# Row statistics for the layer norm, the mixer norm and the PLE norm: partition sum, reciprocal root and spread over partitions reworked across TensorE, VectorE and GpSimd

A Trainium2 kernel in raw Bass, reviewed for correctness before it was run.

## The reference

~~~python
import jax, jax.numpy as jnp
from jax import lax
import numpy as np
D_MODEL = 2048
BATCH = 1
SEQ = 256
DEPTH = 2
DEC_BATCH = 8
DEC_SEQ = 1
PAST_LEN = 2048
PAGE_SIZE = 128
RET_HEADS = 8
RET_HEAD_DIM = 128
RET_WIDTH = RET_HEADS * RET_HEAD_DIM
CONV_CH = D_MODEL - RET_WIDTH
MIX_WIDTH = RET_WIDTH + CONV_CH
CONV_K = 31
P_DIM = 256
RET_CHUNK = 128
ROPE_BASE = 10000.0
EPS = 1e-6
IN_COLS = 4 * RET_WIDTH + 3 * CONV_CH
SPLITS = (RET_WIDTH, 2 * RET_WIDTH, 3 * RET_WIDTH, 4 * RET_WIDTH,
          4 * RET_WIDTH + CONV_CH, 4 * RET_WIDTH + 2 * CONV_CH)
kernel_name = "hymba_retention_conformer_step"
def _rms_norm(x, g):
    xf = x.astype(jnp.float32)
    y = xf * lax.rsqrt(jnp.mean(xf * xf, axis=-1, keepdims=True) + EPS)
    return (y * g.astype(jnp.float32)).astype(x.dtype)
def _layer_norm(x, g, b):
    xf = x.astype(jnp.float32)
    mu = jnp.mean(xf, axis=-1, keepdims=True)
    var = jnp.mean(jnp.square(xf - mu), axis=-1, keepdims=True)
    y = (xf - mu) * lax.rsqrt(var + EPS)
    return (y * g.astype(jnp.float32) + b.astype(jnp.float32)).astype(x.dtype)
def _rope(x, pos):
    half = RET_HEAD_DIM // 2
    inv = ROPE_BASE ** (-jnp.arange(half, dtype=jnp.float32) / half)
    ang = pos.astype(jnp.float32)[:, None] * inv[None, :]
    cos = jnp.cos(ang)[None, :, None, :]
    sin = jnp.sin(ang)[None, :, None, :]
    xf = x.astype(jnp.float32)
    x1, x2 = xf[..., :half], xf[..., half:]
    return jnp.concatenate([x1 * cos - x2 * sin, x1 * sin + x2 * cos], axis=-1)
def _log_gamma():
    return jnp.log1p(-jnp.exp2(-5.0 - jnp.arange(RET_HEADS, dtype=jnp.float32)))
def _retention_chunk(q, k, v, S, log_g):
    L = q.shape[2]
    idx = jnp.arange(L, dtype=jnp.float32)
    rel = idx[:, None] - idx[None, :]
    decay = jnp.where(rel >= 0, jnp.exp(log_g[:, None, None] * jnp.maximum(rel, 0.0)), 0.0)
    scores = jnp.einsum('bhid,bhjd->bhij', q, k) * decay[None]
    o_intra = jnp.einsum('bhij,bhjv->bhiv', scores, v)
    cross_decay = jnp.exp(log_g[:, None] * (idx[None, :] + 1.0))
    o_cross = jnp.einsum('bhid,bhdv->bhiv', q, S) * cross_decay[None, :, :, None]
    k_decay = jnp.exp(log_g[:, None] * (L - 1.0 - idx[None, :]))
    S_new = (jnp.exp(log_g * L)[None, :, None, None] * S
             + jnp.einsum('bhjd,bhjv->bhdv', k * k_decay[None, :, :, None], v))
    return o_intra + o_cross, S_new
def _retention(q, k, v, S0):
    B, H, L, _ = q.shape
    chunk = RET_CHUNK if L % RET_CHUNK == 0 else L
    nc = L // chunk
    log_g = _log_gamma()
    def blocks(t):
        return t.reshape(B, H, nc, chunk, t.shape[-1]).transpose(2, 0, 1, 3, 4)
    def step(S, qkv):
        qc, kc, vc = qkv
        o, S = _retention_chunk(qc, kc, vc, S, log_g)
        return S, o
    S, o = lax.scan(step, S0, (blocks(q), blocks(k), blocks(v)))
    o = o.transpose(1, 2, 0, 3, 4).reshape(B, H, L, RET_HEAD_DIM)
    return o, S
def _mixer(h, S0, buf0, pos, w_in, w_out, g_ret, w_dw, b_dw, g_cn, b_cn, w_pw2, b_pw2):
    Bsz, L, _ = h.shape
    z = h @ w_in
    q, k, v, g_r, a, b, g_c = jnp.split(z, SPLITS, axis=-1)
    heads = lambda t: t.reshape(Bsz, L, RET_HEADS, RET_HEAD_DIM)
    q = _rope(heads(q), pos)
    k = _rope(heads(k), pos) * (RET_HEAD_DIM ** -0.5)
    vf = heads(v).astype(jnp.float32)
    tr = lambda t: t.transpose(0, 2, 1, 3)
    o, S = _retention(tr(q), tr(k), tr(vf), S0.astype(jnp.float32))
    o = tr(o)
    mu = jnp.mean(o, axis=-1, keepdims=True)
    var = jnp.mean(jnp.square(o - mu), axis=-1, keepdims=True)
    o = ((o - mu) * lax.rsqrt(var + EPS)).reshape(Bsz, L, RET_WIDTH) * g_ret.astype(jnp.float32)
    ret_out = o.astype(h.dtype) * jax.nn.silu(g_r)
    u = a * jax.nn.sigmoid(b)
    full = jnp.concatenate([buf0.astype(u.dtype), u], axis=1)
    c = lax.conv_general_dilated(full, w_dw[:, None, :].astype(u.dtype), (1,), 'VALID',
                                 dimension_numbers=('NWC', 'WIO', 'NWC'),
                                 feature_group_count=CONV_CH) + b_dw
    c = jax.nn.silu(_layer_norm(c, g_cn, b_cn))
    c = c @ w_pw2 + b_pw2
    conv_out = c * jax.nn.silu(g_c)
    m = jnp.concatenate([ret_out, conv_out], axis=-1) @ w_out
    return m, S.astype(h.dtype), full[:, -(CONV_K - 1):]
def _trunk(x, p, S_all, buf_all, pos, w_in, w_out, g_ret, w_dw, b_dw, g_cn, b_cn,
           w_pw2, b_pw2, g_pre, g_post, w_ple, g_ple, w_ple_gate):
    new_S, new_buf = [], []
    for i in range(DEPTH):
        hn = _rms_norm(x, g_pre[i])
        m, S, buf = _mixer(hn, S_all[i], buf_all[i], pos, w_in[i], w_out[i], g_ret[i],
                           w_dw[i], b_dw[i], g_cn[i], b_cn[i], w_pw2[i], b_pw2[i])
        h = x + _rms_norm(m, g_post[i])
        e = _rms_norm(p[i] @ w_ple[i], g_ple[i])
        x = h + jax.nn.sigmoid(h @ w_ple_gate[i]) * e
        new_S.append(S)
        new_buf.append(buf)
    return x, jnp.stack(new_S), jnp.stack(new_buf)
def setup_inputs(seed: int = 0) -> dict:
    key = jax.random.key(seed)
    ks = jax.random.split(key, 24)
    f32 = jnp.float32
    nrm = lambda k, shape, s: jax.random.normal(k, shape, f32) * s
    gain = lambda k, shape: 1.0 + 0.02 * jax.random.normal(k, shape, f32)
    return {
        "x_prompt": nrm(ks[0], (BATCH, SEQ, D_MODEL), 1.0),
        "x_sample": nrm(ks[1], (DEC_BATCH, DEC_SEQ, D_MODEL), 1.0),
        "state_ret": nrm(ks[2], (DEPTH, DEC_BATCH, RET_HEADS, RET_HEAD_DIM, RET_HEAD_DIM), 0.05),
        "state_conv": nrm(ks[3], (DEPTH, DEC_BATCH, CONV_K - 1, CONV_CH), 0.5),
        "p_prompt": nrm(ks[4], (DEPTH, BATCH, SEQ, P_DIM), 1.0),
        "p_sample": nrm(ks[5], (DEPTH, DEC_BATCH, DEC_SEQ, P_DIM), 1.0),
        "w_in": nrm(ks[6], (DEPTH, D_MODEL, IN_COLS), D_MODEL ** -0.5),
        "w_out": nrm(ks[7], (DEPTH, MIX_WIDTH, D_MODEL), MIX_WIDTH ** -0.5),
        "g_ret": gain(ks[8], (DEPTH, RET_WIDTH)),
        "w_dw": nrm(ks[9], (DEPTH, CONV_K, CONV_CH), CONV_K ** -0.5),
        "b_dw": nrm(ks[10], (DEPTH, CONV_CH), 0.01),
        "g_cn": gain(ks[11], (DEPTH, CONV_CH)),
        "b_cn": nrm(ks[12], (DEPTH, CONV_CH), 0.01),
        "w_pw2": nrm(ks[13], (DEPTH, CONV_CH, CONV_CH), CONV_CH ** -0.5),
        "b_pw2": nrm(ks[14], (DEPTH, CONV_CH), 0.01),
        "g_pre": gain(ks[15], (DEPTH, D_MODEL)),
        "g_post": gain(ks[16], (DEPTH, D_MODEL)),
        "w_ple": nrm(ks[17], (DEPTH, P_DIM, D_MODEL), P_DIM ** -0.5),
        "g_ple": gain(ks[18], (DEPTH, D_MODEL)),
        "w_ple_gate": nrm(ks[19], (DEPTH, D_MODEL, D_MODEL), D_MODEL ** -0.5),
    }
def reference(x_prompt, x_sample, state_ret, state_conv, p_prompt, p_sample, w_in, w_out,
              g_ret, w_dw, b_dw, g_cn, b_cn, w_pw2, b_pw2, g_pre, g_post, w_ple, g_ple,
              w_ple_gate):
    weights = (w_in, w_out, g_ret, w_dw, b_dw, g_cn, b_cn, w_pw2, b_pw2,
               g_pre, g_post, w_ple, g_ple, w_ple_gate)
    Bp, Lp, _ = x_prompt.shape
    S0_p = jnp.zeros((DEPTH, Bp, RET_HEADS, RET_HEAD_DIM, RET_HEAD_DIM), x_prompt.dtype)
    buf0_p = jnp.zeros((DEPTH, Bp, CONV_K - 1, CONV_CH), x_prompt.dtype)
    pos_p = jnp.arange(Lp, dtype=jnp.int32)
    y_prompt, state_ret_prompt, state_conv_prompt = _trunk(
        x_prompt, p_prompt, S0_p, buf0_p, pos_p, *weights)
    Ls = x_sample.shape[1]
    pos_s = PAST_LEN + jnp.arange(Ls, dtype=jnp.int32)
    y_sample, state_ret_sample, state_conv_sample = _trunk(
        x_sample, p_sample, state_ret, state_conv, pos_s, *weights)
    return (y_prompt, y_sample, state_ret_prompt, state_conv_prompt,
            state_ret_sample, state_conv_sample)
_drawn_inputs = setup_inputs
def setup_inputs(seed=0):
    import zlib
    import numpy as np
    out = dict(_drawn_inputs(seed))
    spreads = {}
    factors = {'g_ret': 52.244,
     'b_dw': 4.937,
     'g_cn': 75.985,
     'b_cn': 151.718,
     'b_pw2': 103.993,
     'g_post': 8.339,
     'g_ple': 13.16}
    for name, (base, spread) in spreads.items():
        noise = np.random.default_rng([zlib.crc32(name.encode()), seed]).standard_normal(out[name].shape)
        drawn = base * np.exp(spread * noise) if base else spread * noise
        out[name] = __import__('jax').numpy.asarray(drawn.astype(out[name].dtype))
    for name, factor in factors.items():
        out[name] = (out[name] * factor).astype(out[name].dtype)
    return out
~~~

## The kernel before

This version passed the check below.

Parts that the change does not touch are left out, as marked.

~~~python
import numpy as np
import concourse.bass as bass
from concourse import mybir
from contextlib import ExitStack
F32 = mybir.dt.float32
F32R = mybir.dt.float32r
ACT = mybir.ActivationFunctionType
ALU = mybir.AluOpType
AX = mybir.AxisListType
P = 128
DEPTH, D_MODEL, SEQ, DEC, PAST = 2, 2048, 256, 8, 2048
HEADS, CONV, TAPS, P_DIM = 8, 1024, 31, 256
EPS = 1e-6
R = SEQ + DEC
KT = D_MODEL // P
CT = CONV // P
PT = P_DIM // P
PAD = TAPS - 1
UW = PAD + R
SLAB = KT * P
RING, RAW = 4, 2
T_C, T_H, T_G, T_W, T_O, T_OP, T_T, TILES = 0, 16, 48, 56, 64, 76, 96, 112
S_C, S_H, S_G, S_W, S_O, S_OP, S_T, SLABS = 0, 16, 48, 56, 60, 72, 80, 96
V_PRE, V_POST, V_PLE, V_RET, V_BDW, V_GCN, V_BCN, V_BPW, V_DW = 0, 16, 32, 48, 56, 64, 72, 80, 88
VW = V_DW + CT * TAPS
K_ID, K_TRI, K_COS, K_SIN = 0, P, 2 * P, 2 * P + R
K_KDEC = K_SIN + R
K_GI = K_KDEC + 2 * HEADS
K_GAM = K_GI + 3 * HEADS
K_END = K_GAM + HEADS
K_MASK = K_END + HEADS
KW = K_MASK + DEC
CONV_0, CONV_H0, CONV_C, CONV_1, CONV_2, CONV_3 = 12, 25, 20, 22, 13, 27
TAPS_DONE = CT * TAPS + 3 + 3 * 2 + 2 * 2 + 3 + 2
# ... lines 35 to 61 left out
M_DONE, E_DONE = 28, 32
# ... lines 63 to 68 left out
class Signals:
    def __init__(self, nc):
        self.vecs_in = nc.alloc_semaphore("vecs_in")
        self.consts_in = nc.alloc_semaphore("consts_in")
        self.x_in = [nc.alloc_semaphore(f"x_in_{g}") for g in range(4)]
        self.p_in = nc.alloc_semaphore("p_in")
        self.convstate_in = nc.alloc_semaphore("convstate_in")
        self.state_in = nc.alloc_semaphore("state_in")
        self.state_out = nc.alloc_semaphore("state_out")
        self.sprompt_out = nc.alloc_semaphore("sprompt_out")
        self.scp_out = nc.alloc_semaphore("scp_out")
        self.scs_out = nc.alloc_semaphore("scs_out")
        self.y_out = nc.alloc_semaphore("y_out")
        self.hi_ready = nc.alloc_semaphore("hi_ready")
        self.lo_ready = nc.alloc_semaphore("lo_ready")
        self.tile_done = nc.alloc_semaphore("tile_done")
        self.xhi_ready = nc.alloc_semaphore("xhi_ready")
        self.xin_ready = nc.alloc_semaphore("xin_ready")
        self.chi_ready = nc.alloc_semaphore("chi_ready")
        self.c_ready = nc.alloc_semaphore("c_ready")
        self.phi_ready = nc.alloc_semaphore("phi_ready")
        self.pin_ready = nc.alloc_semaphore("pin_ready")
        self.rhi_ready = nc.alloc_semaphore("rhi_ready")
        self.ret_ready = nc.alloc_semaphore("ret_ready")
        self.cohi_ready = nc.alloc_semaphore("cohi_ready")
        self.cout_ready = nc.alloc_semaphore("cout_ready")
        self.hhi_ready = nc.alloc_semaphore("hhi_ready")
        self.h_ready = nc.alloc_semaphore("h_ready")
        self.sq_ready = nc.alloc_semaphore("sq_ready")
        self.sq_used = nc.alloc_semaphore("sq_used")
        self.sum_done = nc.alloc_semaphore("sum_done")
        self.stat_scaled = nc.alloc_semaphore("stat_scaled")
        self.stat_rs = nc.alloc_semaphore("stat_rs")
        self.diag_ready = nc.alloc_semaphore("diag_ready")
        self.bcast_done = nc.alloc_semaphore("bcast_done")
        self.bcast_read = nc.alloc_semaphore("bcast_read")
        self.small_set = nc.alloc_semaphore("small_set")
        self.consts_set = nc.alloc_semaphore("consts_set")
        self.pad_set = nc.alloc_semaphore("pad_set")
        self.rfac_step = nc.alloc_semaphore("rfac_step")
        self.tanh_ready = nc.alloc_semaphore("tanh_ready")
        self.u_ready = nc.alloc_semaphore("u_ready")
        self.ust_ready = nc.alloc_semaphore("ust_ready")
        self.tap_done = nc.alloc_semaphore("tap_done")
        self.sconv_step = nc.alloc_semaphore("sconv_step")
        self.gc_ready = nc.alloc_semaphore("gc_ready")
        self.ln_summed = nc.alloc_semaphore("ln_summed")
        self.mean_done = nc.alloc_semaphore("mean_done")
        self.ln_centered = nc.alloc_semaphore("ln_centered")
        self.ln_squared = nc.alloc_semaphore("ln_squared")
        self.ln_scaled = nc.alloc_semaphore("ln_scaled")
        self.silu_ready = nc.alloc_semaphore("silu_ready")
        self.rope_step = nc.alloc_semaphore("rope_step")
        self.rope_done = nc.alloc_semaphore("rope_done")
        self.kv_ready = nc.alloc_semaphore("kv_ready")
        self.stack_hi_ready = nc.alloc_semaphore("stack_hi_ready")
        self.stack_in = nc.alloc_semaphore("stack_in")
        self.scores_done = nc.alloc_semaphore("scores_done")
        self.rows_ready = nc.alloc_semaphore("rows_ready")
        self.p_ready = nc.alloc_semaphore("p_ready")
        self.vbd_ready = nc.alloc_semaphore("vbd_ready")
        self.values_done = nc.alloc_semaphore("values_done")
        self.snew_ready = nc.alloc_semaphore("snew_ready")
        self.sprompt_ready = nc.alloc_semaphore("sprompt_ready")
        self.bn_done = nc.alloc_semaphore("bn_done")
        self.stat_ready = nc.alloc_semaphore("stat_ready")
        self.pool_step = nc.alloc_semaphore("pool_step")
        self.ret_rs = nc.alloc_semaphore("ret_rs")
        self.sample_out_done = nc.alloc_semaphore("sample_out_done")
        self.os_ready = nc.alloc_semaphore("os_ready")
        self.sample_rows_done = nc.alloc_semaphore("sample_rows_done")
        self.og_ready = nc.alloc_semaphore("og_ready")
        self.turn_done = nc.alloc_semaphore("turn_done")
        self.rt_ready = nc.alloc_semaphore("rt_ready")
        self.sg_ready = nc.alloc_semaphore("sg_ready")
        self.h_step = nc.alloc_semaphore("h_step")
        self.e_step = nc.alloc_semaphore("e_step")
        self.gate_step = nc.alloc_semaphore("gate_step")
        self.xnew = nc.alloc_semaphore("xnew")
def build(nc, ctx, x_t, p_t, s_ret, s_conv, vecs_d, consts_d, w_in, w_pw, w_out, w_ple, w_gate,
          y_t, sp_out, scp_out, ss_out, scs_out):
    sb_at = {}
    cursor = [(nc.sbuf_base + 31) // 32 * 32]
    def sb(name, shape, dt=F32, at=None):
        size = int(np.prod(shape[1:])) * 4
        where = cursor[0] if at is None else at
# ... lines 155 to 224 left out
    var_t, rs_t, sc_t, nb_t = (small[:, 124 + 4 * i:127 + 4 * i] for i in range(4))
    minus_half = sm("minus_half", 140, 3)
    mean_sc = sm("mean_sc", 144, 3)
    eps3, zero3 = sm("eps3", 148, 3), sm("zero3", 152, 3)
    held = sm("held", 156, 1)
    ps = [nc.alloc_psum_tensor(f"ps{i}", [P, 512], F32) for i in range(8)]
    accum = ps[0:2]
    ps_tr, ps_st, ps_p, ps_o, ps_s0, ps_s1 = ps[2:8]
    first_banks = [*accum, ps_o, accum[1]]
    ident = cst[:, K_ID:K_ID + P]
    tri = cst[:, K_TRI:K_TRI + P]
    s = Signals(nc)
    raw_in = [nc.alloc_semaphore("raw_even_in"), nc.alloc_semaphore("raw_odd_in")]
    acc_free = [nc.alloc_semaphore("acc_even_free"), nc.alloc_semaphore("acc_odd_free")]
    ST_X, ST_LN, ST_M, ST_E = range(4)
    def stat_at(l, k):
        return 4 * l + k + 1
    def spread_at(l, k):
        return 3 * l + {ST_X: 1, ST_M: 2, ST_E: 3}[k]
    def squares_at(l):
        return 4 + 3 * KT * l
    def vec(l, at, n=1):
        return vecs[:, l, bass.ds(at, n)]
    def wide(ap, shape):
        return ap.unsqueeze(1).to_broadcast(shape)
    def rows(t, tile, n=1):
        return t[:, :, :].rearrange("p k r -> p (k r)")[:, bass.ds(tile * R, n * R)]
    block = ctx.enter_context(nc.Block())
    @block.sync
# ... lines 254 to 295 left out
    def _(pe):
        def gemm(l, pair, bank, slab, slot, at, k_tiles, operands, k_wait=None, among={}, fresh=True):
            pe.wait_ge(acc_free[bank], bank_free_at(l, pair))
            if fresh:
# ... lines 300 to 310 left out
            mm.then_inc(s.tile_done, 1)
        in_a = lambda k: (a_hi[:, k, :], a_lo[:, k, :])
        in_b = lambda k: (b_hi[:, k, :], b_lo[:, k, :])
        in_c = lambda k: (c_hi[:, k, :], c_lo[:, k, :])
        mixed = lambda k: in_b(k) if k < HEADS else in_a(k - HEADS)
        in_p = lambda k: in_a(CT + k)
        def stat_sum(l, k, *bufs):
            for c, (r0, r1) in enumerate(((0, P), (P, 2 * P), (2 * P, R))):
                for buf in bufs:
                    mm = pe.matmul(ps_p[0:r1 - r0, c:c + 1], buf[:, r0:r1], ones[:, 0:1], start=buf is bufs[0],
                                   stop=buf is bufs[-1])
            mm.then_inc(s.sum_done, 1)
        def stat_bcast(l, k):
            pe.wait_ge(s.diag_ready, stat_at(l, k))
            pe.matmul(ps_p[:, 0:P], ones[:, :], diag[:, 0:P], start=True, stop=True)
            pe.matmul(ps_p[:, P:2 * P], ones[:, :], diag[:, P:2 * P], start=True, stop=True)
            pe.matmul(ps_p[:, 2 * P:R], ones[0:DEC, :], diag[0:DEC, 2 * P:R], start=True,
                      stop=True).then_inc(s.bcast_done, 1)
        def ret_scores(l, h):
            n = h + HEADS * l
            pe.wait_ge(s.stack_in, n + 1)
            pe.transpose(ps_tr[:, 0:P], vt[:, 0:P], ident)
            pe.transpose(ps_tr[:, P:2 * P], vt[:, P:2 * P], ident)
# ... lines 334 to 337 left out
            pe.transpose(ps_st[0:32, P:2 * P], cols[:, 32:64], ident)
            pe.matmul(ps_p[:, 0:2 * P], qk[:, 1, 0:P], qk[:, 0, 0:2 * P], start=True, stop=True)
            pe.matmul(ps_p[:, 2 * P:3 * P], qk[:, 1, P:2 * P], qk[:, 0, P:2 * P], start=True,
                      stop=True).then_inc(s.scores_done, 1)
        def ret_values(l, h):
            n = h + HEADS * l
# ... lines 344 to 354 left out
            pe.matmul(ps_s1[:, :], stack[:, 0:P], blocks[:, 4 * P:8 * P], start=True,
                      stop=True).then_inc(s.values_done, 1)
        def ret_samples(l, h):
            pe.wait_ge(s.snew_ready, h + (HEADS * l + 1))
# ... lines 359 to 361 left out
            mm.then_inc(s.sample_out_done, 1)
        def ret_sample_rows(l, h):
            pe.wait_ge(s.os_ready, h + (HEADS * l + 1))
            pe.transpose(ps_st[0:DEC, 3 * P:4 * P], os_t[:, :], ident).then_inc(s.sample_rows_done, 1)
        def ret_turn(l, h):
            pe.wait_ge(s.og_ready, h + (HEADS * l + 1))
            pe.transpose(ps_s0[:, 0:P], og[:, 0, :], ident)
# ... lines 369 to 388 left out
        def head(l, h, prev, turn):
            for j in range(4):
# ... lines 391 to 393 left out
                if prev and j == 3:
                    among = {6: lambda: ret_sample_rows(l, h - 1)}
                gemm(l, 2 * h + (T_H // 2 + j // 2), j % 2, 4 * h + (S_H + j), j, 0, KT, in_a, among=among)
                if prev and j < 3:
                    (ret_scores, ret_values, ret_samples)[j](l, h - 1)
        def sum_x():
            pe.wait_ge(s.sq_used, squares_at(l))
            if l:
                stat_sum(l, ST_X, acc[3 * l % 2])
            else:
                stat_sum(l, ST_X, *(e_buf[:, k, :] for k in range(4)))
        for l in range(DEPTH):
            if l == 0:
                pe.wait_ge(s.consts_set, 1)
            for j in range(4):
                gemm(l, j // 2, j % 2, S_C + j, j, 0, KT, in_a,
                     k_wait=(lambda k: pe.wait_ge(s.xin_ready, KT * l + k + 1)) if j == 0 else None,
                     among={4: sum_x, 14: lambda: stat_bcast(l,
                             ST_X)} if j == 1 and l else {13: sum_x} if j == 1 else {})
                if j == 1 and l == 0:
                    stat_bcast(l, ST_X)
            with pe.Fori(1, 4) as i:
                for j in range(4):
                    gemm(l, 2 * i + j // 2, j % 2, 4 * i + (S_C + j), j, 0, KT, in_a)
            pe.wait_ge(s.consts_in, 16)
            head(l, 0, False, False)
            head(l, 1, True, False)
            with pe.Fori(2, HEADS) as h:
                head(l, h, True, True)
            def mean_over_channels():
                pe.wait_ge(s.ln_summed, 2 * l + 1)
                pe.wait_ge(s.p_ready, HEADS * (l + 1))
                pe.matmul(ps_p[:, 0:R], ones_mean[:, :], acc[(3 * l + 1) % 2][:, :], start=True,
                          stop=True).then_inc(s.mean_done, 1)
            def variance_sum():
                pe.wait_ge(s.ln_centered, l + 1)
                pe.wait_ge(s.ln_summed, 2 * l + 2)
                stat_sum(l, ST_LN, acc[3 * l % 2])
            def variance_bcast():
                pe.wait_ge(s.stat_scaled, stat_at(l, ST_LN))
                stat_bcast(l, ST_LN)
            among = {0: {15: lambda: ret_turn(l, 6)}, 1: {9: mean_over_channels},
                     3: {1: variance_sum, 6: lambda: ret_sample_rows(l, 7)}, 4: {5: variance_bcast,
                             15: lambda: ret_turn(l, 7)}}
            for t in range(CT):
                gemm(l, (T_G + t) // 2, t % 2, S_G + t, t % 4, 0, KT, in_a, among=among.get(t, {}))
                if t < 3:
                    (ret_scores, ret_values, ret_samples)[t](l, 7)
            for j in range(4):
                for e in range(2):
                    gemm(l, (T_W + 2 * j) // 2, e % 2, S_W + j, j, e * CT * P, CT, in_c, fresh=e == 0,
                         k_wait=(lambda k: pe.wait_ge(s.c_ready,
                                                      3 * l + (1, 1, 2, 2, 3, 3, 3,
                                                              3)[k])) if j == 0 and e == 0 else None)
            pe.wait_ge(s.ln_scaled, 2 * l + 2)
            for j in range(4):
                gemm(l, T_O // 2 + j // 2, j % 2, S_O + j, j, 0, KT, mixed,
                     k_wait=(lambda k: pe.wait_ge(s.ret_ready, HEADS * l + k + 2) if k < HEADS
                             else pe.wait_ge(s.cout_ready, CT * l + k - HEADS + 1)) if j == 0 else None)
            with pe.Fori(1, 3) as i:
                for j in range(4):
                    gemm(l, 2 * i + (T_O // 2 + j // 2), j % 2, 4 * i + (S_O + j), j, 0, KT, mixed)
            pe.wait_ge(s.pin_ready, l + 1)
            for n, (kind, _, slab, e) in enumerate(out_and_ple()):
                if kind == "m":
                    gemm(l, (T_OP + n) // 2, n % 2, S_OP + slab, slab % 4, 0, KT, mixed)
                else:
                    gemm(l, (T_OP + n) // 2, n % 2, S_OP + slab, slab % 4, e * PT * P, PT, in_p, fresh=e == 0)
                if T_OP + n == T_O + M_DONE + 1:
                    pe.wait_ge(s.sq_used, squares_at(l) + M_DONE)
                    stat_sum(l, ST_M, acc[(3 * l + 1) % 2])
            stat_bcast(l, ST_M)
            def sum_e():
                pe.wait_ge(s.sq_used, squares_at(l) + E_DONE)
                pe.wait_ge(s.bcast_read, spread_at(l, ST_M))
                stat_sum(l, ST_E, acc[3 * l % 2])
            three_tiles(l, T_T, S_T, in_b, lambda k: pe.wait_ge(s.h_ready, 4 * l + k // 4 + 1),
                        {0: sum_e, 3: lambda: stat_bcast(l, ST_E)})
            gemm(l, T_T // 2 + 1, 1, S_T + 3, 3, 0, KT, in_b)
            with pe.Fori(1, 4) as i:
                for j in range(4):
                    gemm(l, 2 * i + (T_T // 2 + j // 2), j % 2, 4 * i + (S_T + j), j, 0, KT, in_b)
            pe.wait_ge(s.bcast_read, spread_at(l, ST_E))
    @block.scalar
    def _(act):
        def next_hi(l, body, slot, tile, cols=SLAB):
            act.wait_ge(raw_in[slot % RAW], body * 32 + 16 * (SLABS // 2 * l + 3 + slot // 2))
            act.wait_ge(s.tile_done, tile_done_at(l, tile))
            nc.scalar.activation(whi[:, slot, 0:cols], raw[:, slot % RAW, 0:cols], ACT.Copy).then_inc(s.hi_ready, 1)
        def square(n, side, src):
            act.wait_ge(s.sq_used, n - 1)
            nc.scalar.activation(sq[:, side, :], src, ACT.Square).then_inc(s.sq_ready, 1)
# ... lines 486 to 579 left out
        def channel_silu(l, c):
            act.wait_ge(s.ln_scaled, 2 * l + 1 + c // 4)
            nc.scalar.activation(c_buf[:, c, :], c_buf[:, c, :], ACT.Silu, bias=vec(l, V_BCN + c),
                                 scale=vec(l, V_GCN + c)).then_inc(s.silu_ready, 1)
# ... lines 584 to 603 left out
        for l in range(DEPTH):
# ... lines 605 to 607 left out
            else:
                act.wait_ge(s.sum_done, 1)
            act.dma_start(ust[:, :, 0:PAD, :], s_conv[P * l:P * l + P, :].rearrange("p (c k b) -> p c k b", c=CT,
                    k=PAD)).then_inc(s.convstate_in, 16)
# ... lines 612 to 665 left out
            act.wait_ge(s.sprompt_out, 16 * HEADS * (l + 1) + 1)
            def tile_out(n, side, dst, gain):
                act.wait_ge(s.tile_done, tile_done_at(l, n + T_O))
                square(n + squares_at(l), side, accum[side][:, 0:R])
                nc.scalar.activation(dst, accum[side][:, 0:R], ACT.Copy, scale=vec(l, gain)).then_inc(acc_free[side], 1)
            def out_body(i, cols=(SLAB,) * 4):
                for j in range(4):
# ... lines 673 to 727 left out
    def _(dve):
        v = nc.vector
        dw = lambda l, at: vecs[:, l, bass.ds(at + V_DW, 1)]
        def lo(l, body, slot, cols=SLAB):
            dve.wait_ge(s.hi_ready, body * 4 + (SLABS * l + slot + 1))
            v.tensor_tensor(wlo[:, slot, 0:cols], raw[:, slot % RAW, 0:cols], whi[:, slot, 0:cols].bitcast(F32),
                            ALU.subtract).then_inc(s.lo_ready, 1)
        def x_lo(l, t):
            dve.wait_ge(s.xhi_ready, t + (KT * l + 1))
            v.scalar_tensor_tensor(rows(a_lo, t), rows(x, t), vec(l, t + V_PRE), rows(a_hi, t).bitcast(F32),
                                   ALU.mult, ALU.subtract).then_inc(s.xin_ready, 1)
        def stat_scale(l, k, width):
            dve.wait_ge(s.sum_done, stat_at(l, k))
            v.tensor_scalar(st[:, 0:2], ps_p[:, 0:2], 1.0 / width, EPS, ALU.mult, ALU.add)
            v.tensor_scalar(st[0:DEC, 2:3], ps_p[0:DEC, 2:3], 1.0 / width, EPS, ALU.mult,
                            ALU.add).then_inc(s.stat_scaled, 1)
        def stat_diag(l, k):
            dve.wait_ge(s.stat_rs, stat_at(l, k))
            v.tensor_scalar(diag[:, 0:P], ident, rs[:, 0:1], None, ALU.mult)
            v.tensor_scalar(diag[:, P:2 * P], ident, rs[:, 1:2], None, ALU.mult)
            v.tensor_scalar(diag[0:DEC, 2 * P:R], cst[0:DEC, K_ID:K_ID + DEC], rs[0:DEC, 2:3], None,
                            ALU.mult).then_inc(s.diag_ready, 1)
        def stat_read(l, k, dst, by=1.0):
            dve.wait_ge(s.bcast_done, stat_at(l, k))
            v.tensor_scalar(dst[:, :], ps_p[:, 0:R], by, None, ALU.mult).then_inc(s.bcast_read, 1)
        def factors(l):
            at = 6 * l
            dve.wait_ge(s.bcast_read, spread_at(l, ST_X))
            v.tensor_tensor(r2, rs[:, 0:2], rs[:, 0:2], ALU.mult).then_inc(s.rfac_step, 1)
            v.tensor_copy(rx3[:, 0:2], rs[:, 0:2]).then_inc(s.rfac_step, 1)
            v.tensor_copy(rs8[:, 0, :], r_x[:, SEQ:R]).then_inc(s.rfac_step, 1)
            v.tensor_scalar(rs8[:, 1, :], r_x[:, SEQ:R], P ** -0.5, None, ALU.mult).then_inc(s.rfac_step, 1)
            dve.wait_ge(s.rfac_step, at + 4)
            v.tensor_tensor(kk, cst[:, K_KDEC:K_KDEC + 16].rearrange("p (h c) -> p h c", c=2),
                            wide(r2, [P, HEADS, 2]), ALU.mult)
            v.tensor_tensor(gi, cst[:, K_GI:K_GI + 24].rearrange("p (h c) -> p h c", c=3), wide(rx3, [P, HEADS, 3]),
                            ALU.mult).then_inc(s.rfac_step, 1)
            dve.wait_ge(s.rfac_step, at + 5)
            v.tensor_tensor(g2, gi, gi, ALU.mult).then_inc(s.rfac_step, 1)
        def conv_b(l, ct, first=False):
            dve.wait_ge(s.tile_done, tile_done_at(l, 2 * ct))
            v.tensor_tensor(tmp[0][:, :], accum[0][:, 0:R], r_x[:, :], ALU.mult).then_inc(acc_free[0], 1)
        def conv_a(l, ct, first=False):
            dve.wait_ge(s.tile_done, tile_done_at(l, 2 * ct + 1))
# ... lines 772 to 780 left out
        def taps(l, done, ct, k0, k1, first, last):
# ... lines 782 to 784 left out
            for m in range(first, last):
                src = u_flat[:, bass.ds(ct * UW + (k0 + m), SEQ)]
                w = dw(l, ct * TAPS + (k0 + m))
                if m == 0 and k0 == 0:
                    dve.wait_ge(s.u_ready, ct + (CT * l + 1))
                    v.tensor_scalar(even, src, w, vec(l, ct + V_BDW), ALU.mult, ALU.add).then_inc(s.tap_done, 1)
                elif m == 0:
                    dve.wait_ge(s.tap_done, done)
                    v.scalar_tensor_tensor(even, src, w, even, ALU.mult, ALU.add).then_inc(s.tap_done, 1)
                elif m == 1:
                    dve.wait_ge(s.tap_done, done + 1)
                    v.tensor_scalar(odd, src, w, None, ALU.mult).then_inc(s.tap_done, 1)
                else:
                    out = odd if m % 2 else even
                    dve.wait_ge(s.tap_done, done + (m - 1))
                    v.scalar_tensor_tensor(out, src, w, out, ALU.mult, ALU.add).then_inc(s.tap_done, 1)
            if last == k1 - k0:
                dve.wait_ge(s.tap_done, done + (k1 - k0))
                v.tensor_tensor(even, even, odd, ALU.add).then_inc(s.tap_done, 1)
        def sample_products(l, half):
            if half == 0:
# ... lines 806 to 814 left out
        def sample_sums(l, half):
            dve.wait_ge(s.sconv_step, 5 * l + 2 * half + 1)
            n = CT // 2 * DEC
            v.tensor_reduce(r_t[:, half * n:half * n + n], sprod[:, :, :, :].rearrange("p c b k -> p (c b) k"), AX.X,
                            ALU.add).then_inc(s.sconv_step, 1)
            if half:
                dve.wait_ge(s.sconv_step, 5 * l + 4)
                bias = vecs[:, l, V_BDW:V_BDW + CT].unsqueeze(2).to_broadcast([P, CT, DEC])
                v.tensor_tensor(c_buf[:, :, SEQ:R], r_t[:, 0:CT * DEC].rearrange("p (c b) -> p c b", c=CT), bias,
                                ALU.add).then_inc(s.sconv_step, 1)
        def ret_scores(l, h):
            dve.wait_ge(s.scores_done, h + HEADS * l)
# ... lines 827 to 831 left out
        def ret_state(l, h):
# ... lines 833 to 837 left out
            v.scalar_tensor_tensor(s_new[:, 4 * P:8 * P], s_new[:, 4 * P:8 * P], gamma, ps_s1[:, :], ALU.mult,
                                   ALU.add).then_inc(s.snew_ready, 1)
            v.bn_stats(bn[:, 0:6], ps_o[:, 0:P])
            v.bn_stats(bn[:, 6:12], ps_o[:, P:2 * P]).then_inc(s.bn_done, 1)
# ... lines 842 to 861 left out
        def head(l, h, prev, turn, beside):
# ... lines 863 to 877 left out
            dve.wait_ge(s.rope_step, 2 * n + 2)
            v.tensor_tensor(qk[:, :, :], zs[:, :, :], zw[:, :, :], ALU.add).then_inc(s.rope_done, 1)
            beside[1]()
            if turn:
# ... lines 882 to 887 left out
            v.tensor_tensor(qks[:, :, :], qk[:, :, SEQ:R], rs8, ALU.mult)
            v.tensor_tensor(vs[:, :], vt[:, SEQ:R], r_x[:, SEQ:R], ALU.mult).then_inc(s.kv_ready, 1)
            beside[2]()
            dve.wait_ge(s.stack_hi_ready, n + 1)
# ... lines 892 to 900 left out
            dve.wait_ge(s.sg_ready, n + 1)
            v.tensor_tensor(gz[:, :], accum[1][:, 0:R], r_x[:, :], ALU.mult).then_inc(acc_free[1], 1)
            lo(l, body, 3)
        def parts(l, segments):
# ... lines 905 to 913 left out
        dve.wait_ge(s.small_set, 1)
        v.memset(st[:, 2:3], 1.0).then_inc(acc_free[0], 1)
        v.memset(eps3, EPS)
        v.memset(minus_half, -0.5).then_inc(acc_free[1], 1)
        v.memset(rx3[:, 2:3], 1.0).then_inc(s.rt_ready, 1)
        v.memset(ones[:, :], 1.0).then_inc(s.sg_ready, 1)
        v.memset(ones_mean[:, :], 1.0 / CONV).then_inc(s.consts_set, 1)
        v.memset(r_x[:, 0:1], 0.0).then_inc(s.gc_ready, 1)
        v.memset(r_t[:, 0:1], 0.0).then_inc(s.sprompt_out, 1)
        v.memset(r_t[:, 1:2], 0.0).then_inc(s.sq_used, 1)
        v.memset(r_t[:, 2:3], 0.0).then_inc(s.ret_ready, 1)
        dve.wait_ge(s.gc_ready, 1)
        dve.wait_ge(s.vecs_in, 16)
# ... lines 927 to 932 left out
        for g in range(1, 4):
            dve.wait_ge(s.sq_ready, g + 1)
            dve.wait_ge(s.sq_used, g)
            v.tensor_tensor(e_buf[:, 0:4, :], e_buf[:, 0:4, :], e_buf[:, 4 * g:4 * g + 4, :],
                            ALU.add).then_inc(s.sq_used, 1)
        lo(0, 0, 2)
        dve.wait_ge(s.consts_in, 16)
        for l in range(DEPTH):
            last = l == DEPTH - 1
            v.memset(u_buf[:, :, 0:PAD], 0.0).then_inc(s.pad_set, 1)
            dve.wait_ge(s.pad_set, l + 1)
            stat_scale(l, ST_X, D_MODEL)
            stat_diag(l, ST_X)
            stat_read(l, ST_X, r_x)
            dve.wait_ge(s.bcast_read, spread_at(l, ST_X))
            for j in range(4):
                (conv_b, conv_a)[j % 2](l, j // 2, j == 1 and l == 0)
                if j == 0:
                    lo(l, 0, 3)
                lo(l, 1, j)
                if j == 1:
                    factors(l)
                if j % 2:
                    conv_u(l, j // 2)
# ... lines 957 to 987 left out
            assert at[0] == TAPS_DONE
            def channel_sum(src, dst):
                v.tensor_reduce(dst[:, :], src[:, :, :].rearrange("p c r -> p r c"), AX.X,
                                ALU.add).then_inc(s.ln_summed, 1)
            def gate_in(t):
                dve.wait_ge(s.tile_done, tile_done_at(l, T_G + t))
# ... lines 994 to 999 left out
            dve.wait_ge(s.sconv_step, 5 * (l + 1))
            channel_sum(c_buf, acc[(3 * l + 1) % 2])
            gate_in(0)
            ret_scores(l, 8)
            dve.wait_ge(s.mean_done, l + 1)
            v.tensor_tensor(c_buf[:, :, :], c_buf[:, :, :], wide(ps_p[:, 0:R], [P, CT, R]),
                            ALU.subtract).then_inc(s.ln_centered, 1)
            lo(l, 13, 0)
            ret_lo(l, 7)
            gate_in(1)
            ret_state(l, 8)
            dve.wait_ge(s.ln_squared, l + 1)
            channel_sum(ln_sq, acc[3 * l % 2])
            lo(l, 13, 1)
            gate_in(2)
            stat_scale(l, ST_LN, CONV)
            lo(l, 13, 2)
            stat_diag(l, ST_LN)
            ret_stats(l, 8)
            gate_in(3)
            lo(l, 13, 3)
            dve.wait_ge(s.bcast_done, stat_at(l, ST_LN))
            for half in range(2):
                part = c_buf[:, 4 * half:4 * half + 4, :]
                v.tensor_tensor(part, part, wide(ps_p[:, 0:R], [P, 4, R]), ALU.mult).then_inc(s.ln_scaled, 1)
            def c_low(part, c0, c1):
                dve.wait_ge(s.chi_ready, 3 * l + part + 1)
                v.tensor_tensor(c_lo[:, c0:c1, :], c_buf[:, c0:c1, :], c_hi[:, c0:c1, :].bitcast(F32),
                                ALU.subtract).then_inc(s.c_ready, 1)
            gate_in(4)
            ret_gate(l, 8)
            lo(l, 14, 0)
            gate_in(5)
            ret_lo(l, 8)
# ... lines 1034 to 1041 left out
            for j in range(4):
                for e in range(2):
                    c = 2 * j + e
                    dve.wait_ge(s.tile_done, tile_done_at(l, T_W + c))
                    v.scalar_tensor_tensor(gc_buf[:, c, :], accum[e][:, 0:R], vec(l, V_BPW + c), gc_buf[:, c, :],
                                           ALU.add, ALU.mult).then_inc(acc_free[e], 1)
                    if e == 0 and j:
                        lo(l, 15, j - 1)
# ... lines 1050 to 1059 left out
            lo(l, 15, 3)
            with dve.Fori(0, 2) as i:
                for j in range(4):
                    lo(l, 16 + i, j)
            for body in (18, 19):
                for j in range(4):
                    lo(l, body, j, (SLAB, 4 * PT * P)[j % 2])
            lo(l, 20, 0)
            lo(l, 20, 1)
            stat_scale(l, ST_M, D_MODEL)
            stat_diag(l, ST_M)
            stat_read(l, ST_M, r_t)
            dve.wait_ge(s.bcast_read, spread_at(l, ST_M))
            dve.wait_ge(acc_free[1], read_out_at(l, (T_O + M_DONE) // 2 - 1))
            group = lambda t, g: t[:, 4 * g:4 * g + 4, :]
            def scale_m(g):
                v.tensor_tensor(group(m_buf, g), group(m_buf, g), wide(r_t[:, :], [P, 4, R]),
                                ALU.mult).then_inc(s.h_step, 1)
            def add_m(g, behind):
                dve.wait_ge(s.h_step, 8 * l + behind)
                v.tensor_tensor(group(x, g), group(x, g), group(m_buf, g), ALU.add).then_inc(s.h_step, 1)
            def h_lo(g):
                dve.wait_ge(s.hhi_ready, 4 * l + g + 1)
# ... lines 1083 to 1102 left out
            def gate_add(t, side):
                dve.wait_ge(s.gate_step, t + (KT * l + 1))
                v.tensor_tensor(rows(x, t), rows(x, t), tmp[2 + side][:, :], ALU.add).then_inc(s.xnew, 1)
            def gate_tiles(i, last_body=False):
                e = rows(e_buf, 4 * i, 4).rearrange("p (k r) -> p k r", k=4)
                v.tensor_tensor(e, e, wide(r_t[:, :], [P, 4, R]), ALU.mult).then_inc(s.e_step, 1)
                dve.wait_ge(s.e_step, i + (4 * l + 1))
                for j in range(4):
                    t = 4 * i + j
                    gate_mul(t, 2 * i + j // 2, j % 2)
                    gate_add(t, j % 2)
                    if not last and (not isinstance(i, int) or t):
                        x_lo(l + 1, t - 1)
                    if not last_body or (j < 2 and not last):
                        lo(l, 21 + i, j)
            stat_scale(l, ST_E, D_MODEL)
            stat_diag(l, ST_E)
            stat_read(l, ST_E, r_t, 0.5)
            dve.wait_ge(s.bcast_read, spread_at(l, ST_E))
            gate_tiles(0)
            with dve.Fori(1, 3) as i:
                gate_tiles(i)
            gate_tiles(3, last_body=True)
            if not last:
                x_lo(l + 1, KT - 1)
                lo(l + 1, 0, 2)
    @block.gpsimd
    def _(pool):
        def add_square(n, buf, first):
            pool.wait_ge(s.sq_ready, n + 1)
            pool.wait_ge(s.sq_used, n)
            if first:
                nc.gpsimd.tensor_copy(buf[:, :], sq[:, n % 2, :]).then_inc(s.sq_used, 1)
            else:
                nc.gpsimd.tensor_tensor(buf[:, :], buf[:, :], sq[:, n % 2, :], ALU.add).then_inc(s.sq_used, 1)
        def root(l, k):
            pool.wait_ge(s.stat_scaled, stat_at(l, k))
            nc.gpsimd.tensor_tensor(rs, st, minus_half, ALU.pow).then_inc(s.stat_rs, 1)
        def ret_root(l, h):
            n = h + HEADS * l
            at = 5 * n
            pool.wait_ge(s.stat_ready, n + 1)
            g2_h = small[:, bass.ds(h * 3 + 56, 3)]
            gi_h = small[:, bass.ds(h * 3 + 32, 3)]
            nc.gpsimd.tensor_tensor(var_t, mv[:, :, 1], g2_h, ALU.mult).then_inc(s.pool_step, 1)
            pool.wait_ge(s.pool_step, at + 1)
            nc.gpsimd.tensor_tensor(var_t, var_t, eps3, ALU.add).then_inc(s.pool_step, 1)
            pool.wait_ge(s.pool_step, at + 2)
            nc.gpsimd.tensor_tensor(rs_t, var_t, minus_half, ALU.pow).then_inc(s.pool_step, 1)
            pool.wait_ge(s.pool_step, at + 3)
            nc.gpsimd.tensor_tensor(sc_t, rs_t, gi_h, ALU.mult).then_inc(s.pool_step, 1)
            pool.wait_ge(s.pool_step, at + 4)
            nc.gpsimd.tensor_tensor(mean_sc, mv[:, :, 0], sc_t, ALU.mult).then_inc(s.pool_step, 1)
            pool.wait_ge(s.pool_step, at + 5)
            nc.gpsimd.tensor_tensor(nb_t, zero3, mean_sc, ALU.subtract).then_inc(s.ret_rs, 1)
        for l in range(DEPTH):
            root(l, ST_X)
# ... lines 1160 to 1163 left out
            pool.wait_ge(s.mean_done, l + 1)
            pool.wait_ge(s.sum_done, stat_at(l, ST_LN))
            m_sum, e_sum = acc[(3 * l + 1) % 2], acc[3 * l % 2]
            for n in range(T_OP - T_O):
# ... lines 1168 to 1176 left out
def kernel(x_prompt, x_sample, state_ret, state_conv, p_prompt, p_sample, w_in, w_out, g_ret, w_dw,
# ... lines 1178 to 1221 left out
    args = [nc.dram_tensor(k, w.shape, F32, kind="ExternalInput").ap() for k, w in ins.items()]
    args += [nc.dram_tensor(k, shape, F32, kind="ExternalOutput").ap() for k, shape in outs.items()]
# ... lines 1224 to 1233 left out
~~~

## The change

For three of the four norms in a layer, the sum over partitions and its spread to all partitions become one matmul with an all-ones stationary operand, which leaves the total for every token on every partition of `ps_p`. VectorE scales it and adds epsilon into `diag`, and GpSimd raises the whole tile to the power -1/2 into `r_t`, which the later multiplies read. This removes the diagonal matrices and the second matmul round for those norms, and the copy out of PSUM for the mixer norm and the PLE norm. The norm on `x` keeps the old path, because the per-token column form in `rs` is still needed, so the spread semaphores now count once per layer.

~~~diff
--- before.py
+++ after.py
@@ -238,10 +238,10 @@
     acc_free = [nc.alloc_semaphore("acc_even_free"), nc.alloc_semaphore("acc_odd_free")]
     ST_X, ST_LN, ST_M, ST_E = range(4)
     def stat_at(l, k):
         return 4 * l + k + 1
-    def spread_at(l, k):
-        return 3 * l + {ST_X: 1, ST_M: 2, ST_E: 3}[k]
+    def spread_at(l):
+        return l + 1
     def squares_at(l):
         return 4 + 3 * KT * l
     def vec(l, at, n=1):
         return vecs[:, l, bass.ds(at, n)]
@@ -319,10 +319,12 @@
                 for buf in bufs:
                     mm = pe.matmul(ps_p[0:r1 - r0, c:c + 1], buf[:, r0:r1], ones[:, 0:1], start=buf is bufs[0],
                                    stop=buf is bufs[-1])
             mm.then_inc(s.sum_done, 1)
-        def stat_bcast(l, k):
-            pe.wait_ge(s.diag_ready, stat_at(l, k))
+        def stat_everywhere(buf):
+            pe.matmul(ps_p[:, 0:R], ones[:, :], buf[:, :], start=True, stop=True).then_inc(s.sum_done, 1)
+        def stat_bcast(l):
+            pe.wait_ge(s.diag_ready, spread_at(l))
             pe.matmul(ps_p[:, 0:P], ones[:, :], diag[:, 0:P], start=True, stop=True)
             pe.matmul(ps_p[:, P:2 * P], ones[:, :], diag[:, P:2 * P], start=True, stop=True)
             pe.matmul(ps_p[:, 2 * P:R], ones[0:DEC, :], diag[0:DEC, 2 * P:R], start=True,
                       stop=True).then_inc(s.bcast_done, 1)
@@ -407,12 +409,11 @@
                 pe.wait_ge(s.consts_set, 1)
             for j in range(4):
                 gemm(l, j // 2, j % 2, S_C + j, j, 0, KT, in_a,
                      k_wait=(lambda k: pe.wait_ge(s.xin_ready, KT * l + k + 1)) if j == 0 else None,
-                     among={4: sum_x, 14: lambda: stat_bcast(l,
-                             ST_X)} if j == 1 and l else {13: sum_x} if j == 1 else {})
+                     among={4: sum_x, 14: lambda: stat_bcast(l)} if j == 1 and l else {13: sum_x} if j == 1 else {})
                 if j == 1 and l == 0:
-                    stat_bcast(l, ST_X)
+                    stat_bcast(l)
             with pe.Fori(1, 4) as i:
                 for j in range(4):
                     gemm(l, 2 * i + j // 2, j % 2, 4 * i + (S_C + j), j, 0, KT, in_a)
             pe.wait_ge(s.consts_in, 16)
@@ -427,15 +428,11 @@
                           stop=True).then_inc(s.mean_done, 1)
             def variance_sum():
                 pe.wait_ge(s.ln_centered, l + 1)
                 pe.wait_ge(s.ln_summed, 2 * l + 2)
-                stat_sum(l, ST_LN, acc[3 * l % 2])
-            def variance_bcast():
-                pe.wait_ge(s.stat_scaled, stat_at(l, ST_LN))
-                stat_bcast(l, ST_LN)
+                stat_everywhere(acc[3 * l % 2])
             among = {0: {15: lambda: ret_turn(l, 6)}, 1: {9: mean_over_channels},
-                     3: {1: variance_sum, 6: lambda: ret_sample_rows(l, 7)}, 4: {5: variance_bcast,
-                             15: lambda: ret_turn(l, 7)}}
+                     3: {1: variance_sum, 6: lambda: ret_sample_rows(l, 7)}, 4: {15: lambda: ret_turn(l, 7)}}
             for t in range(CT):
                 gemm(l, (T_G + t) // 2, t % 2, S_G + t, t % 4, 0, KT, in_a, among=among.get(t, {}))
                 if t < 3:
                     (ret_scores, ret_values, ret_samples)[t](l, 7)
@@ -460,21 +457,20 @@
                 else:
                     gemm(l, (T_OP + n) // 2, n % 2, S_OP + slab, slab % 4, e * PT * P, PT, in_p, fresh=e == 0)
                 if T_OP + n == T_O + M_DONE + 1:
                     pe.wait_ge(s.sq_used, squares_at(l) + M_DONE)
-                    stat_sum(l, ST_M, acc[(3 * l + 1) % 2])
-            stat_bcast(l, ST_M)
+                    stat_everywhere(acc[(3 * l + 1) % 2])
             def sum_e():
                 pe.wait_ge(s.sq_used, squares_at(l) + E_DONE)
-                pe.wait_ge(s.bcast_read, spread_at(l, ST_M))
-                stat_sum(l, ST_E, acc[3 * l % 2])
+                pe.wait_ge(s.stat_scaled, stat_at(l, ST_M))
+                stat_everywhere(acc[3 * l % 2])
             three_tiles(l, T_T, S_T, in_b, lambda k: pe.wait_ge(s.h_ready, 4 * l + k // 4 + 1),
-                        {0: sum_e, 3: lambda: stat_bcast(l, ST_E)})
+                        {0: sum_e})
             gemm(l, T_T // 2 + 1, 1, S_T + 3, 3, 0, KT, in_b)
             with pe.Fori(1, 4) as i:
                 for j in range(4):
                     gemm(l, 2 * i + (T_T // 2 + j // 2), j % 2, 4 * i + (S_T + j), j, 0, KT, in_b)
-            pe.wait_ge(s.bcast_read, spread_at(l, ST_E))
+            pe.wait_ge(s.stat_scaled, stat_at(l, ST_E))
     @block.scalar
     def _(act):
         def next_hi(l, body, slot, tile, cols=SLAB):
             act.wait_ge(raw_in[slot % RAW], body * 32 + 16 * (SLABS // 2 * l + 3 + slot // 2))
@@ -740,20 +736,24 @@
             dve.wait_ge(s.sum_done, stat_at(l, k))
             v.tensor_scalar(st[:, 0:2], ps_p[:, 0:2], 1.0 / width, EPS, ALU.mult, ALU.add)
             v.tensor_scalar(st[0:DEC, 2:3], ps_p[0:DEC, 2:3], 1.0 / width, EPS, ALU.mult,
                             ALU.add).then_inc(s.stat_scaled, 1)
-        def stat_diag(l, k):
-            dve.wait_ge(s.stat_rs, stat_at(l, k))
+        def stat_wide(l, k, by):
+            width = CONV if k == ST_LN else D_MODEL
+            dve.wait_ge(s.sum_done, stat_at(l, k))
+            v.tensor_scalar(diag[:, :], ps_p[:, 0:R], by / width, by * EPS, ALU.mult, ALU.add).then_inc(s.stat_scaled, 1)
+        def stat_diag(l):
+            dve.wait_ge(s.stat_rs, stat_at(l, ST_X))
             v.tensor_scalar(diag[:, 0:P], ident, rs[:, 0:1], None, ALU.mult)
             v.tensor_scalar(diag[:, P:2 * P], ident, rs[:, 1:2], None, ALU.mult)
             v.tensor_scalar(diag[0:DEC, 2 * P:R], cst[0:DEC, K_ID:K_ID + DEC], rs[0:DEC, 2:3], None,
                             ALU.mult).then_inc(s.diag_ready, 1)
-        def stat_read(l, k, dst, by=1.0):
-            dve.wait_ge(s.bcast_done, stat_at(l, k))
-            v.tensor_scalar(dst[:, :], ps_p[:, 0:R], by, None, ALU.mult).then_inc(s.bcast_read, 1)
+        def stat_read(l, dst):
+            dve.wait_ge(s.bcast_done, spread_at(l))
+            v.tensor_copy(dst[:, :], ps_p[:, 0:R]).then_inc(s.bcast_read, 1)
         def factors(l):
             at = 6 * l
-            dve.wait_ge(s.bcast_read, spread_at(l, ST_X))
+            dve.wait_ge(s.bcast_read, spread_at(l))
             v.tensor_tensor(r2, rs[:, 0:2], rs[:, 0:2], ALU.mult).then_inc(s.rfac_step, 1)
             v.tensor_copy(rx3[:, 0:2], rs[:, 0:2]).then_inc(s.rfac_step, 1)
             v.tensor_copy(rs8[:, 0, :], r_x[:, SEQ:R]).then_inc(s.rfac_step, 1)
             v.tensor_scalar(rs8[:, 1, :], r_x[:, SEQ:R], P ** -0.5, None, ALU.mult).then_inc(s.rfac_step, 1)
@@ -941,11 +941,11 @@
             last = l == DEPTH - 1
             v.memset(u_buf[:, :, 0:PAD], 0.0).then_inc(s.pad_set, 1)
             dve.wait_ge(s.pad_set, l + 1)
             stat_scale(l, ST_X, D_MODEL)
-            stat_diag(l, ST_X)
-            stat_read(l, ST_X, r_x)
-            dve.wait_ge(s.bcast_read, spread_at(l, ST_X))
+            stat_diag(l)
+            stat_read(l, r_x)
+            dve.wait_ge(s.bcast_read, spread_at(l))
             for j in range(4):
                 (conv_b, conv_a)[j % 2](l, j // 2, j == 1 and l == 0)
                 if j == 0:
                     lo(l, 0, 3)
@@ -1011,18 +1011,17 @@
             dve.wait_ge(s.ln_squared, l + 1)
             channel_sum(ln_sq, acc[3 * l % 2])
             lo(l, 13, 1)
             gate_in(2)
-            stat_scale(l, ST_LN, CONV)
+            stat_wide(l, ST_LN, 1.0)
             lo(l, 13, 2)
-            stat_diag(l, ST_LN)
             ret_stats(l, 8)
             gate_in(3)
             lo(l, 13, 3)
-            dve.wait_ge(s.bcast_done, stat_at(l, ST_LN))
+            dve.wait_ge(s.stat_rs, stat_at(l, ST_LN))
             for half in range(2):
                 part = c_buf[:, 4 * half:4 * half + 4, :]
-                v.tensor_tensor(part, part, wide(ps_p[:, 0:R], [P, 4, R]), ALU.mult).then_inc(s.ln_scaled, 1)
+                v.tensor_tensor(part, part, wide(r_t[:, :], [P, 4, R]), ALU.mult).then_inc(s.ln_scaled, 1)
             def c_low(part, c0, c1):
                 dve.wait_ge(s.chi_ready, 3 * l + part + 1)
                 v.tensor_tensor(c_lo[:, c0:c1, :], c_buf[:, c0:c1, :], c_hi[:, c0:c1, :].bitcast(F32),
                                 ALU.subtract).then_inc(s.c_ready, 1)
@@ -1065,12 +1064,10 @@
                 for j in range(4):
                     lo(l, body, j, (SLAB, 4 * PT * P)[j % 2])
             lo(l, 20, 0)
             lo(l, 20, 1)
-            stat_scale(l, ST_M, D_MODEL)
-            stat_diag(l, ST_M)
-            stat_read(l, ST_M, r_t)
-            dve.wait_ge(s.bcast_read, spread_at(l, ST_M))
+            stat_wide(l, ST_M, 1.0)
+            dve.wait_ge(s.stat_rs, stat_at(l, ST_M))
             dve.wait_ge(acc_free[1], read_out_at(l, (T_O + M_DONE) // 2 - 1))
             group = lambda t, g: t[:, 4 * g:4 * g + 4, :]
             def scale_m(g):
                 v.tensor_tensor(group(m_buf, g), group(m_buf, g), wide(r_t[:, :], [P, 4, R]),
@@ -1114,12 +1111,10 @@
                     if not last and (not isinstance(i, int) or t):
                         x_lo(l + 1, t - 1)
                     if not last_body or (j < 2 and not last):
                         lo(l, 21 + i, j)
-            stat_scale(l, ST_E, D_MODEL)
-            stat_diag(l, ST_E)
-            stat_read(l, ST_E, r_t, 0.5)
-            dve.wait_ge(s.bcast_read, spread_at(l, ST_E))
+            stat_wide(l, ST_E, 4.0)
+            dve.wait_ge(s.stat_rs, stat_at(l, ST_E))
             gate_tiles(0)
             with dve.Fori(1, 3) as i:
                 gate_tiles(i)
             gate_tiles(3, last_body=True)
@@ -1136,9 +1131,13 @@
             else:
                 nc.gpsimd.tensor_tensor(buf[:, :], buf[:, :], sq[:, n % 2, :], ALU.add).then_inc(s.sq_used, 1)
         def root(l, k):
             pool.wait_ge(s.stat_scaled, stat_at(l, k))
-            nc.gpsimd.tensor_tensor(rs, st, minus_half, ALU.pow).then_inc(s.stat_rs, 1)
+            if k == ST_X:
+                nc.gpsimd.tensor_tensor(rs, st, minus_half, ALU.pow).then_inc(s.stat_rs, 1)
+            else:
+                nc.gpsimd.tensor_tensor(r_t[:, :], diag[:, :], minus_half[:, 0:1].to_broadcast([P, R]),
+                                        ALU.pow).then_inc(s.stat_rs, 1)
         def ret_root(l, h):
             n = h + HEADS * l
             at = 5 * n
             pool.wait_ge(s.stat_ready, n + 1)
~~~

## The check

The check is the build for the chip, then a run in the instruction-level simulator with its race detector on. The run must end, and the outputs must be finite and agree with the reference within bounds. The ways it can end:

A. it passes
B. a data race: two accesses to the same memory (SBUF, PSUM or DRAM) that nothing orders, a PSUM bank conflict among them
C. a semaphore race: a wait that different increments can meet, or an increment or clear that is not ordered with a wait and can change what the wait sees
D. deadlock or hang: instructions wait on each other for ever, whether the build finds the cycle, the simulator stops, or the run times out
E. NaN or inf turns up in an output or on the way
F. wrong values: finite, but they differ from the reference by more than the check allows
G. a read of memory that was never written or still holds another tile's data, or an access out of bounds
H. the build refuses the kernel: no space, an operand or instruction that the hardware rules do not allow, or a check of the builder such as low-precision accumulation
I. the chip stops the program with an error

## The review, before the run

**Semaphore counts.**
- `sum_done` still rises four times a layer: `stat_sum` for ST_X and three calls of `stat_everywhere`. `stat_at` = 4l+k+1 holds.
- `stat_scaled` rises four times: one `stat_scale` and three `stat_wide`. `stat_rs` rises once per `root`, also four.
- `diag_ready`, `bcast_done` and `bcast_read` now rise once a layer, and every visible wait uses `spread_at(l)` = l+1.
- Each of these semaphores is raised by one engine only.
- A hidden two-argument `spread_at` call would fail at build. None is visible.

**`ps_p`.**
- Layer norm: `variance_sum` waits for `ln_centered`, so VectorE has finished reading the mean. `stat_wide` reads after `sum_done`.
- The next PE write is the ST_M sum. It follows `pe.wait_ge(s.ln_scaled, 2 * l + 2)`, which VectorE raises after that read.
- The ST_E sum waits for `stat_scaled` at ST_M. Next layer's `stat_sum` follows the end-of-layer wait on `stat_scaled` at ST_E. The weaker waits suffice because `stat_wide` is now the last reader of the bank.

**`diag`.**
- Layer-norm `stat_wide` overwrites what `stat_bcast` read. VectorE passed `bcast_done` in `stat_read` first.
- For ST_M, ST_E and next layer's `stat_diag`, VectorE has waited on `stat_rs`, so GpSimd's read is over.
- All 128×264 elements are written before GpSimd reads them, including partitions 8..127 of the sample columns.

**`r_t`, now written by GpSimd.** This deserves the least trust, since it gains a new writer and a new live period in the layer norm.
- `sample_sums` uses it as scratch. VectorE passes `dve.wait_ge(s.sconv_step, 5 * (l + 1))` before the layer norm, so that use ends before `stat_scaled`.
- The two layer-norm multiplies precede `stat_wide(l, ST_M, 1.0)` in VectorE order. All `scale_m` reads precede `stat_wide(l, ST_E, 4.0)`. GpSimd writes only after those increments.
- Relying on in-order VectorE completion is not new. `stat_scale` already signals two writes with one increment.
- Each reader waits for the matching `stat_rs`. Next layer's scratch writes come after VectorE passed the ST_E wait.
- An overlay of `r_t` or `diag` in the omitted allocations could still break this. Nothing visible suggests one.

**Accumulators `acc`.** GpSimd starts `m_sum` and `e_sum` after `sum_done` at ST_LN. The M buffer becomes next layer's x accumulator, and `root(l, ST_M)` already implies that the PE read ended.

**Deadlock.**
- PE loses waits and gains none stronger, so it cannot add a cycle by itself.
- VectorE's layer-norm wait on `stat_rs` moves after `ret_stats(l, 8)`. The old order forced GpSimd to run `root(l, ST_LN)` before head 7's `ret_root`, and that order still works.
- What `sum_e` needs from VectorE, the first two `h_ready` groups and `stat_wide(ST_M)` among it, is ahead of `stat_wide(ST_E)` in VectorE order.
- `three_tiles` gets `{0: sum_e}`. Its body is not shown, but it already accepted a sparse dictionary.

**Lost ordering on PE.** Dropping the `diag_ready` waits removes incidental VectorE-to-PE order. Tiles still wait on `acc_free`, `h_ready` and `c_ready`, and `ret_turn` on `og_ready`. Each `gemm` has its own `acc_free` wait, so the old wait never stood in for bank release.

**Operands and shapes.**
- `ones` is 128×128 and `acc` is 128×264, the shape `mean_over_channels` already uses. 264 fp32 columns fit one 2 KiB bank, per the Trainium skill's PSUM page.
- GpSimd reads and writes SBUF only.
- `minus_half[:, 0:1].to_broadcast([P, R])` is a stride-0 read of an initialised column, and `pow` already runs on that engine.

**Numerics.**
- Layer norm divides by `CONV`, the other two by `D_MODEL`.
- For ST_E, (4·mean + 4·EPS)^-0.5 is 0.5·(mean + EPS)^-0.5, which replaces the old `by=0.5`.
- The argument is at least `EPS`, so no NaN arises.
- `r_x` still comes through the old path, and `rs` is read only by ST_X consumers.

Chances: A 86%, B 4%, C 1%, D 2%, E 1%, F 2%, G 1%, H 3%, I 0%.
Forecast: A.

## The result

The version passed the check. It also gave the right result on a Trainium2 chip.

## Why

The change passes because each buffer that changes its writer or last reader still has a semaphore between the two sides, and the counts were renumbered consistently.

**Counts.** `diag_ready`, `bcast_done` and `bcast_read` now rise once a layer, so they end at 2, and their visible waits use `spread_at(l)`, which is 1 and then 2. Leaving `dve.wait_ge(s.bcast_done, stat_at(l, k))` would have been a small slip. Layer 0 asks for 1 and passes, but layer 1 asks for 5 and would wait for ever. `sum_done`, `stat_scaled` and `stat_rs` still rise four times a layer, so `stat_at` stays right for them.

**`ps_p`.** The old layer norm multiplied straight from this bank; the new one, after the mean subtraction, reads it only in `stat_wide`. The ST_M sum comes after PE's `pe.wait_ge(s.ln_scaled, 2 * l + 2)`, which VectorE raises after that read. Between ST_M and ST_E stands `pe.wait_ge(s.stat_scaled, stat_at(l, ST_M))`, and before the next layer's sum stands `pe.wait_ge(s.stat_scaled, stat_at(l, ST_E))`. The increment sits on `stat_wide` itself, the last reader. Without such an order PE could write a bank VectorE is still reading. These waits need not be its only source: the next layer's `xin_ready` targets, for one, are raised on VectorE after `stat_wide(l, ST_E, 4.0)`.

**`r_t`.** GpSimd now writes it.
- `sample_sums` uses its first 64 columns as scratch. `dve.wait_ge(s.sconv_step, 5 * (l + 1))` closes that before the layer norm's `stat_scaled`, which GpSimd awaits.
- The layer-norm multiplies read it and raise `ln_scaled`. PE waits for that, then raises `sum_done` for ST_M. VectorE waits for that in `stat_wide`, and GpSimd writes after the resulting `stat_scaled`. This is a full semaphore chain.
- The `gate_tiles` reads raise `e_step`, and each call waits for its own.
- For `scale_m` against the ST_E write, the shown order is VectorE program order and the `h_step` waits in `add_m`. The calls are partly left out.

Reading `r_t` without `dve.wait_ge(s.stat_rs, stat_at(l, ST_LN))` would race with GpSimd.

**`diag`.** It is now a full 128 by 264 input to GpSimd. The old diagonal filled only `diag[0:DEC, 2 * P:R]` of the sample columns. `stat_wide` writes `diag[:, :]`, so every element GpSimd reads is fresh. VectorE has waited on `bcast_done` or the previous `stat_rs` before each overwrite. Writing only the first eight rows of the sample columns, as `stat_scale` does in `st`, would, unless a left-out line fills the other rows, have fed unwritten bytes to `pow`.

**Numbers.** The all-ones stationary operand puts the total for each token on every partition. `width` is `CONV` for the layer norm and `D_MODEL` otherwise. With `by` = 4.0, the root of (4·mean + 4·EPS) inverted is half of (mean + EPS)^-0.5, which replaces the old factor 0.5. Passing 0.5 as `by` would have given a factor of 1.41 instead.

**Deadlock.** On VectorE, `stat_wide(l, ST_LN, 1.0)` comes first, then `ret_stats(l, 8)`, then the wait on `stat_rs`. GpSimd's `root` for the layer norm waits only for the earlier `stat_scaled`, so VectorE's later wait can be met.

No run with any of these waits removed is shown, so every slip named above is not run. The left-out lines, among them the allocations and GpSimd's order of `root` calls, are settled only by the pass.

## On a chip

The version gave the right result on a Trainium2 chip, so the result itself is not open. One correct run does not show that every timing is safe: the Trainium skill's PSUM page says two engines on one bank and quadrant are not arbitrated, so the `ps_p` order rests on the waits in the code.

## The review in hindsight

The forecast was right. The deciding steps were the recount of the three spread semaphores to l+1 and the observation that `stat_wide` became the last reader of `ps_p`, which is why the waits on `stat_scaled` suffice.

One argument was thinner than the code allows. For the `r_t` reads, the review leans on "Relying on in-order VectorE completion is not new", which is precedent. For the layer norm a semaphore chain closes the case: the multiplies raise `ln_scaled`, PE waits for 2l+2 before its ST_M sum, and `stat_wide` waits for that sum. For the gate reads, `dve.wait_ge(s.e_step, i + (4 * l + 1))` does the same work. For the `scale_m` reads, the `h_step` waits in `add_m` could have been named too.

## What to carry to other kernels

When a statistic moves to another engine or skips a hop, list for each buffer its new last reader and new writer, and find the semaphore between them. When a semaphore shared by several uses loses some of them, recount it for every trip: an old target can pass in the first layer and be out of reach in the second. When a partial tile becomes a full-tile operand, check that every row and column is written first, and follow constant factors through the root.
